# A change to a kernel

A Trainium2 kernel in raw Bass. Each change is traced through the code before it is run; then its result is given, and at the end why.

## The inputs

From the reference program:

~~~python
D_MODEL = 1024
BATCH = 1
SEQ = 256
DEPTH = 2
HEAD_DIM = 64
EPS = 1e-6
SWA_Q_HEADS = 8
SWA_KV_HEADS = 2
SWA_GROUP = SWA_Q_HEADS // SWA_KV_HEADS
WINDOW = 128
BLOCK = 128
SWA_WIDTH = SWA_Q_HEADS * HEAD_DIM
KV_WIDTH = SWA_KV_HEADS * HEAD_DIM
SSM_WIDTH = D_MODEL // 2
SSM_GROUP_CH = 16
SSM_GROUPS = SSM_WIDTH // SSM_GROUP_CH
SSM_STATE = 64
DT_MIN = 0.001
DT_MAX = 0.1
EVEN_IN = SWA_WIDTH + 2 * KV_WIDTH + SSM_WIDTH
EVEN_MIX = SWA_WIDTH + SSM_WIDTH
SB_HEADS = D_MODEL // HEAD_DIM
SB_WIDTH = SB_HEADS * HEAD_DIM
SB_BLOCK = 128
D_FF = -(-8 * D_MODEL // (3 * 256)) * 256
N_EVEN = (DEPTH + 1) // 2
N_ODD = DEPTH // 2
DEPTH_2 = 1
M_HEADS = 4
M_HEAD_DIM = 128
M_WIDTH = M_HEADS * M_HEAD_DIM
CONV_W = 4
CHUNK = 128
A_HEADS = 8
A_HEAD_DIM = 64
A_WIDTH = A_HEADS * A_HEAD_DIM
DIL_PATTERNS = ((128, 1), (512, 4), (2048, 16))
N_BUCKETS = 32
MAX_DISTANCE = 2048
MIX_WIDTH = M_WIDTH + A_WIDTH
IN_COLS = 3 * M_WIDTH + 2 * M_HEADS + 3 * A_WIDTH
PEER_HEADS = 8
def setup_inputs(seed=0):
    out = dict(first_inputs(seed))
    for name, value in second_inputs(seed + 1).items():
        if name != "x":
            out[name + "_2"] = value
    return out
def setup_inputs(seed=0):
    import zlib
    import numpy as np
    out = dict(_drawn_inputs(seed))
    spreads = {}
    factors = {'even_norm': 7.186,
     'q_norm': 8.0,
     'k_norm': 8.0,
     'sinks': 4.777,
     'ssm_a_re': 8.0,
     'ssm_b_re': 3.072,
     'ssm_b_im': 3.118,
     'ssm_c_re': 3.052,
     'ssm_c_im': 3.043,
     'ssm_b_glu': 8.0,
     'odd_norm': 4.078,
     'norm1_g_2': 4.67,
     'conv_b_2': 6.433,
     'ig_b_2': 200.0,
     'mh_norm_g_2': 8.0,
     'skip_m_2': 8.0,
     'qn_g_2': 8.0,
     'kn_g_2': 8.0,
     'norm2_g_2': 8.0,
     'w_query_2': 5.814,
     'sub_keys1_2': 5.986,
     'sub_keys2_2': 5.9,
     'expert_u_2': 6.449,
     'expert_v_2': 5.792}
    for name, (base, spread) in spreads.items():
        noise = np.random.default_rng([zlib.crc32(name.encode()), seed]).standard_normal(out[name].shape)
        drawn = base * np.exp(spread * noise) if base else spread * noise
        out[name] = __import__('jax').numpy.asarray(drawn.astype(out[name].dtype))
    for name, factor in factors.items():
        out[name] = (out[name] * factor).astype(out[name].dtype)
    return out
~~~

## The kernel

This version passes the check below. Parts that the changes do not touch are left out, as marked.

~~~python
from contextlib import ExitStack
import numpy as np
import concourse.bass as bass
from concourse import mybir
P = 128
D = 1024
T = 256
NT = T // P
KC = D // P
RING = 3
UNROLL = 2 * RING
FC = 2816 // P
# ... lines 13 to 23 left out
HALF = NE1 // 2
# ... lines 25 to 55 left out
NORM_BANKS = [(0, 1, 2, 3)] + [(5, 7, 0, 1)] * 3 + [(6, 7, 0, 1), (6, 7, 0, 1)]
# ... lines 57 to 65 left out
def strip_names():
    names = []
    def mlp(n):
        names.extend([(n, "gate", 0), (n, "up", 0)])
        for c in range(1, FC):
            names.extend([(n, "gate", c), (n, "up", c), (n, "down", c - 1)])
# ... lines 72 to 117 left out
def build(nc, A, out):
    with ExitStack() as ctx:
# ... lines 120 to 138 left out
        tokens_r = sb("tokens_r", [P, TOKENS_AT + KC * 2 * T], F32R)
# ... lines 140 to 152 left out
        ps = ctx.enter_context(nc.psum_tensor("ps", [P, 8, 512], F32))
# ... lines 154 to 323 left out
        hT_high = sem("hT_high")
        hT_low = sem("hT_low")
# ... lines 326 to 432 left out
        def norm_at(i, c):
            bank = NORM_BANKS[i][c // 2]
            return ps[:, bank, (c % 2) * T:(c % 2 + 1) * T]
        def in_bank(n):
            return (6, 7, 0, 1, 2, 3)[n]
        def up_bank(e):
            return (4, 5, 2)[e % 3] if e < HALF else 5 - e % 2
# ... lines 440 to 445 left out
        def by_head(bank, a):
            return ps[:, bank, a * P:(a + 1) * P].rearrange("p (g x) -> p g x", g=4)[:, :, 0:4].rearrange(
# ... lines 448 to 464 left out
            tokens = A["x"].rearrange("b (a p) d -> p (b a) d", p=P)
            for a in range(NT):
                small_load(sp, "x%d" % a, x_s[:, a, :], tokens[:, a, :])
            for n in range(RING):
                sp.dma_start(ring[:, n, :], A["strips"][n]).then_inc(strip_landed[n], 16)
            small_load(sp, "ssm", e_BC.rearrange("p a b c d -> p (a b c d)"), A["ssm_bc"])
            small_load(sp, "ssm", e_B.rearrange("p a b c -> p (a b c)"), A["ssm_b"])
            small_load(sp, "const", const[:, N_FIRST:], A["const"][:, N_FIRST:])
            rounds = NS // RING
            with sp.Fori(1, rounds) as i:
                for j in range(RING):
                    sp.wait_ge(low_ready, RING * i + (j + 1 - RING))
                    sp.dma_start(ring[:, j, :], A["strips"][RING * i + j]).then_inc(strip_landed[j], 16)
            for n in range(rounds * RING, NS):
                sp.wait_ge(low_ready, n + 1 - RING)
                sp.dma_start(ring[:, n % RING, :], A["strips"][n]).then_inc(strip_landed[n % RING], 16)
            result = out.rearrange("b (a p) d -> p (b a) d", p=P)
            for a in range(NT):
                for b in range(2):
                    sp.wait_ge(x_ready, 4 * (len(NORMS) - 1) + 2 * a + b + 1)
                    cols = slice(b * 512, (b + 1) * 512)
                    sp.dma_start(result[:, a, cols], x_s[:, a, cols]).then_inc(out_done, 16)
            sp.wait_ge(out_done, 64)
        @block.tensor
        def _(pe):
            def split(n, i=None):
                pe.wait_ge(high_ready, n + 1 if i is None else UNROLL * i + (n + 1))
                return w_hi[:, n % RING, :], w_lo[:, n % RING, :], n, i
            def low_halves(w):
                n, i = w[2:]
                pe.wait_ge(low_ready, n + 1 if i is None else UNROLL * i + (n + 1))
            def mm3(out, l_hi, l_lo, r_hi, r_lo, start, stop, **kw):
                pe.matmul(out, l_hi, r_hi, start=start, stop=False, **kw)
                pe.matmul(out, l_lo, r_hi, start=False, stop=False, **kw)
                return pe.matmul(out, l_hi, r_lo, start=False, stop=stop, **kw)
            def input_ready(fresh, c):
                if fresh is not None:
                    pe.wait_ge(hT_low, KC * fresh + c + 1)
            def high_input_ready(fresh, c):
                if fresh is not None:
                    pe.wait_ge(hT_high, KC * fresh + c + 1)
            def strip_fm(out, w, fresh=None, x=hT):
                for c in range(KC):
                    input_ready(fresh, c)
                    cols = slice(c * P, (c + 1) * P)
                    pe.matmul(out, w[0][:, cols], x[:, c, 0, :], start=c == 0, stop=False)
                    pe.matmul(out, w[0][:, cols], x[:, c, 1, :], start=False, stop=False)
                low_halves(w)
                for c in range(KC):
                    mm = pe.matmul(out, w[1][:, c * P:(c + 1) * P], x[:, c, 0, :], start=False,
                                   stop=c == KC - 1)
                mm.then_inc(strip_done, 1)
            def strip_two(outs, ws, fresh, x=hT):
                for c in range(KC):
                    cols = slice(c * P, (c + 1) * P)
                    high_input_ready(fresh, c)
                    pe.matmul(outs[0], ws[0][0][:, cols], x[:, c, 0, :], start=c == 0, stop=False)
                    if c == 0:
                        low_halves(ws[0])
                    pe.matmul(outs[0], ws[0][1][:, cols], x[:, c, 0, :], start=False, stop=False)
                    pe.matmul(outs[1], ws[1][0][:, cols], x[:, c, 0, :], start=c == 0, stop=False)
                low_halves(ws[1])
                for c in range(KC):
                    pe.matmul(outs[1], ws[1][1][:, c * P:(c + 1) * P], x[:, c, 0, :], start=False, stop=False)
                for out, w in zip(outs, ws):
                    for c in range(KC):
                        input_ready(fresh, c)
                        mm = pe.matmul(out, w[0][:, c * P:(c + 1) * P], x[:, c, 1, :], start=False,
                                       stop=c == KC - 1)
                    mm.then_inc(strip_done, 1)
            def wide_high(bank, w, chunks, fresh=None):
                for c in chunks:
                    input_ready(fresh, c)
                    mm = pe.matmul(bank, w[0][:, c * P:(c + 1) * P], hT[:, c].rearrange("p s t -> p (s t)"),
                                   start=c == 0, stop=False, skip_group_check=True)
                return mm
            def strip_wide(bank, w, fresh=None, late=0):
                wide_high(bank, w, range(KC - late), fresh)
                low_halves(w)
                for c in range(KC):
                    mm = pe.matmul(bank[:, 0:T], w[1][:, c * P:(c + 1) * P], hT_hi[:, c, :], start=False,
                                   stop=c == KC - 1, skip_group_check=True)
                if late:
                    mm = wide_high(bank, w, range(KC - late, KC))
                mm.then_inc(strip_done, 1)
            def strip_pair(banks, ws, fresh):
                first, second = banks
                for c in range(KC):
                    cols = slice(c * P, (c + 1) * P)
                    high_input_ready(fresh, c)
                    pe.matmul(first[:, 0:T], ws[0][0][:, cols], hT_hi[:, c, :], start=c == 0, stop=False,
                              skip_group_check=True)
                    if c == 0:
                        low_halves(ws[0])
                    pe.matmul(first[:, 0:T], ws[0][1][:, cols], hT_hi[:, c, :], start=False,
                              stop=c == KC - 1, skip_group_check=True)
                    pe.matmul(second[:, 0:T], ws[1][0][:, cols], hT_hi[:, c, :], start=c == 0, stop=False,
                              skip_group_check=True)
                low_halves(ws[1])
                for c in range(KC):
                    pe.matmul(second[:, 0:T], ws[1][1][:, c * P:(c + 1) * P], hT_hi[:, c, :], start=False,
                              stop=c == KC - 1, skip_group_check=True)
                for bank, w in zip(banks, ws):
                    for c in range(KC):
                        input_ready(fresh, c)
                        mm = pe.matmul(bank[:, T:2 * T], w[0][:, c * P:(c + 1) * P], hT_lo[:, c, :],
                                       start=False, stop=c == KC - 1, skip_group_check=True)
                    mm.then_inc(strip_done, 1)
            nproj = [0]
            def proj_bank():
                m = nproj[0]
                nproj[0] += 1
                if m >= 2:
                    pe.wait_ge(evac, m - 1)
                return 4 + m % 2
            def proj_fm(name, fresh=None, x=hT):
                w = split(AT[name])
                strip_fm(ps[:, proj_bank(), 0:T], w, fresh, x)
            def proj_two(names, fresh, x=hT):
                ws = [split(AT[name]) for name in names]
                strip_two([ps[:, proj_bank(), 0:T] for name in names], ws, fresh, x)
            def values(j):
                w = split(AT[("odd", "v", j)])
                def times(a, b, x, part, stop=False):
                    return pe.matmul(ps[:, VALUE_BANKS[2 * a + b], :], x[:, j, a * P:(a + 1) * P],
                                     w[part][:, 512 * b:512 * b + 512], start=j == 0 and x is hT_hi and part == 0,
                                     stop=stop)
                if j == KC - 1:
                    input_ready(2, j)
                    low_halves(w)
                    for a in range(NT):
                        for b in range(2):
                            times(a, b, hT_hi, 0)
                            times(a, b, hT_lo, 0)
                            mm = times(a, b, hT_hi, 1, True)
                        if a == 0:
                            mm.then_inc(v_half, 1)
                else:
                    high_input_ready(2, j)
                    for part in range(2):
                        if part:
                            low_halves(w)
                        for a in range(NT):
                            for b in range(2):
                                times(a, b, hT_hi, part)
                    input_ready(2, j)
                    for a in range(NT):
                        for b in range(2):
                            mm = times(a, b, hT_lo, 0)
                mm.then_inc(strip_done, 1)
            def proj_tm_pair(name, g, between=None):
                b = proj_bank()
                for half in range(2):
                    if half and between is not None:
                        between()
                    w = split(AT[name + (2 * g + half,)])
                    for a in range(NT):
                        for c in range(4):
                            cols, tok = slice(c * T, (c + 1) * T), slice(a * P, (a + 1) * P)
                            o = ps[:, b, a * T:(a + 1) * T]
                            pe.matmul(o, hT_hi[:, 4 * half + c, tok], w[0][:, cols],
                                      start=half == 0 and a == 0 and c == 0, stop=False, skip_group_check=True)
                            pe.matmul(o, hT_lo[:, 4 * half + c, tok], w[0][:, cols], start=False, stop=False,
                                      skip_group_check=True)
                    low_halves(w)
                    for a in range(NT):
                        for c in range(4):
# ... lines 632 to 699 left out
            def head_sums(sq, chunks, bank):
                for a in range(NT):
                    for c in range(chunks):
                        mm = pe.matmul(ps[:, bank, 16 * a:16 * a + 16], sq[:, c, a * P:(a + 1) * P],
                                       k("head_sel", 16 * c, 16 * c + 16), start=(c == 0), stop=(c == chunks - 1))
                mm.then_inc(sq_summed, 1)
            def head_rows(sq, bank):
                for c in range(8):
                    g = c % 4
                    mm = pe.matmul(ps[32 * g:32 * g + 32, bank, 0:T], k("pair_sel", 32 * (c // 4), 32 * (c // 4) + 32),
                                   sq[:, c, :], start=(c < 4), stop=(c >= 4), skip_group_check=True)
                mm.then_inc(sq_summed, 1)
            def heads_turned(sums, bank):
                for a in range(NT):
                    mm = pe.transpose(ps[:, bank, a * P:(a + 1) * P], sums[:, a * P:(a + 1) * P], ident)
                mm.then_inc(sq_turned, 1)
            def key_spread(head, first, chunks, bank):
                for c in range(chunks):
                    for a in range(NT):
                        for g in range(2):
# ... lines 720 to 722 left out
                            mm = pe.matmul(ps[g * HD:(g + 1) * HD, bank + c // 2, cols:cols + P], wide, ident,
# ... lines 724 to 875 left out
            def mlp(n, name):
                base = AT[(name, "gate", 0)]
                def gate_up(strip, bank, i=None):
                    strip_wide(ps[:, bank, :], split(strip, i), late=1)
                    strip_wide(ps[:, bank + 2, :], split(strip + 1, i))
# ... lines 881 to 898 left out
            def odd():
                def query_key(j, n, fresh=None):
                    strip_fm(ps[:, odd_bank(j, n), 0:T], split(AT[("odd", "qk"[n], j)]), fresh)
# ... lines 902 to 1008 left out
                    mm.then_inc(qkm_done, 1)
                proj_fm(("mix", "z", 0))
                proj_fm(("mix", "z", 1))
                for h in range(MH):
                    pe.wait_ge(qkm_out, h + 1)
                    pe.matmul(ps[:, h, 0:T], m_km[:, h, 0:P], m_qm[:, h, :], start=True, stop=True)
                    pe.matmul(ps[:, h, T:3 * P], m_km[:, h, P:T], m_qm[:, h, P:T], start=True,
                              stop=True).then_inc(st_done, 1)
                proj_fm(("mix", "z", 2))
                proj_fm(("mix", "z", 3))
                pe.wait_ge(evac, GATE_EVAC + 15)
                pe.wait_ge(cols_out, 1)
                for h in range(MH):
                    pe.wait_ge(s_ready, h + 1)
                    vh = m_vm[:, :, h * P:(h + 1) * P]
                    o = ps[:, 6 + h // 2, (h % 2) * T:(h % 2 + 1) * T]
                    pe.matmul(o, vh[:, 0, :], m_s[:, h, 0:T], start=(h % 2 == 0), stop=False,
                              skip_group_check=True)
                    pe.matmul(o[:, P:T], vh[:, 1, :], m_s[:, h, T:3 * P], start=False, stop=True,
                              skip_group_check=True).then_inc(num_done, 1)
                for h in range(MH):
                    pick = k("all_sel", MH * h, MH * h + MH)
                    pe.matmul(ps[0:MH, 0, 0:T], pick, m_s[:, h, 0:T], start=(h == 0), stop=False,
                              skip_group_check=True)
                    mm = pe.matmul(ps[0:MH, 0, P:T], pick, m_s[:, h, T:3 * P], start=False,
                                   stop=(h == MH - 1), skip_group_check=True)
                mm.then_inc(num_done, 1)
                proj_tm_pair(("mix", "va"), 0)
                pe.wait_ge(hm_sq, 1)
                pe.wait_ge(hm_used, 1)
                for h in range(MH):
                    mm = pe.matmul(ps[0:MH, 6, 0:T], k("all_sel", MH * h, MH * h + MH), m_dn[:, h, :],
                                   start=(h == 0), stop=(h == MH - 1))
                mm.then_inc(hm_summed, 1)
                pe.wait_ge(probs, 3)
                for n in range(NH):
                    if n >= 4:
                        pe.wait_ge(pT_out, NH + n - 3)
                    for b in range(3):
                        mm = pe.transpose(ps[:, n % 4, b * P:(b + 1) * P], m_S[:, n, b * P:(b + 1) * P], ident)
                    mm.then_inc(pT_done, 1)
                proj_tm_pair(("mix", "va"), 1)
                pe.wait_ge(rs_ready, 3)
                for h in range(MH):
                    pe.matmul(ps[:, 6 + h // 2, (h % 2) * T:(h % 2 + 1) * T],
                              k("head_row", h * P, (h + 1) * P)[0:MH], m_row[0:MH, 9, :], start=True,
                              stop=True).then_inc(hm_wide, 1)
                pe.wait_ge(evac, nproj[0])
                pe.wait_ge(pT_out, 2 * NH)
                for n, (jq, half, jk, vc) in enumerate(MIX_HEADS):
                    j = n // 2
                    o = ps[HD * half:HD * half + HD, 4 + j // 2, (j % 2) * T:(j % 2 + 1) * T]
                    pe.matmul(o, m_va[:, 0, vc:vc + HD], m_PT[:, n, 0:T], start=(j % 2 == 0), stop=False,
                              skip_group_check=True)
                    mm = pe.matmul(o[:, P:T], m_va[:, 1, vc:vc + HD], m_PT[:, n, T:3 * P], start=False,
                                   stop=True, skip_group_check=True)
                    if n % 2:
                        mm.then_inc(pv_done, 1)
                out_rows(2, "mix", range(KC))
            def peer():
                first = nproj[0]
                def key_scores(s):
                    pe.wait_ge(evac, first + s + 1)
                    if s >= 2:
                        pe.wait_ge(key_out, s - 1)
                    for a in range(NT):
                        mm = pe.matmul(ps[:, 2 + s % 2, a * P:(a + 1) * P],
                                       r_q[:, s % 3, a * P:(a + 1) * P],
                                       keys_s[:, s % 2, (s // 2) * P:(s // 2 + 1) * P],
                                       start=True, stop=True)
                    mm.then_inc(key_done, 1)
                proj_two([("peer", "q", 0), ("peer", "q", 1)], 5, r_x)
                widen_scale(5)
                for s in range(2, 2 * PH):
                    proj_fm(("peer", "q", s), None, r_x)
                    if s == 2:
                        small_wait(pe, "keys")
                        pe.wait_ge(scale_ready, len(SCALED_OUT))
                    key_scores(s - 2)
                key_scores(2 * PH - 2)
# ... lines 1089 to 1095 stand in the diff
                        pe.wait_ge(up_sum, UNROLL * i + (e + 1 - behind))
                    elif e >= behind:
# ... lines 1098 to 1104 stand in the diff
                    pe.wait_ge(onehot_ready, count(1))
                    pe.wait_ge(gate_free, count(1))
                    for q in range(4):
                        for part in range(2):
                            mm = pe.matmul(ps[:, 6 + g % 2, q * HALF:(q + 1) * HALF],
                                           oh_second[:, g % 3, q * P:(q + 1) * P],
                                           oh_gate[:, g % 3, (2 * q + part) * HALF:(2 * q + part + 1) * HALF],
# ... lines 1112 to 1121 stand in the diff
                    if e == rest:
                        pe.wait_ge(route_ready, 1)
                        for n in range(3):
                            for a in range(NT):
                                mm = pe.transpose(ps[:, 6 + n // 2, (n % 2) * T + a * P:(n % 2) * T + (a + 1) * P],
                                                  xn[:, 0, n * T + a * P:n * T + (a + 1) * P], ident)
                        mm.then_inc(eT_done, 1)
                def pair_behind(half, e, i=None):
                    if e % 2:
                        scatter(half, e - 1, i)
                        scatter(half, e, i)
                def ahead(half, e):
                    if e % 2 == 0:
                        scatter(half, e)
# ... lines 1136 to 1142 stand in the diff
                    ahead(0, e)
                base = AT[("peer", "v", 0)]
                def down(e, i=None):
                    w = split(base + e, i)
                    pe.wait_ge(ff_ready, 2 * FC + e + 1 if i is None else UNROLL * i + (2 * FC + e + 1))
                    rows(w, a_hi[:, e % 2, :], a_lo[:, e % 2, :], e == 0 and i is None, e == NV - 1)
                def down_and_gate(e, i):
                    down(e, i)
                    pair_behind(1, e, i)
                for e in range(UNROLL):
                    down_and_gate(e, None)
                with pe.Fori(1, HALF // UNROLL) as i:
                    for e in range(UNROLL):
                        down_and_gate(e, i)
                for e in range(rest, HALF):
                    down(e)
                    ahead(1, e)
                def product(i, bank, a, b, first, last):
                    at, cols = slice(a * P, (a + 1) * P), slice(b * 512, (b + 1) * 512)
                    pe.matmul(ps[:, bank, :], s_hi[:, i % 2, at], b_hi[:, i % 2, cols], start=first, stop=False)
                    pe.matmul(ps[:, bank, :], s_lo[:, i % 2, at], b_hi[:, i % 2, cols], start=False, stop=False)
                    return pe.matmul(ps[:, bank, :], s_hi[:, i % 2, at], b_lo[:, i % 2, cols], start=False,
                                     stop=last)
                def pair(i):
                    first, last = i == 0, i == PAIRS - 1
                    pe.wait_ge(pair_high, 6 * (i + 1))
                    pe.wait_ge(pair_low, 6 * i + 5)
                    product(i, 4, 0, 0, first, last)
                    product(i, 0, 2, 1, False, False)
                    product(i, 2, 3, 6, False, False)
                    pe.wait_ge(pair_low, 6 * (i + 1))
                    product(i, 7, 6, 4, first, last)
                    product(i, 5, 4, 3, first, last)
                    product(i, 6, 5, 5, first, last)
                    product(i, 1, 7, 2, False, False).then_inc(pair_done, 1)
                for n in range(HALF, HALF + LEAD):
                    down(n)
                for i in range(PAIRS):
                    pair(i)
                    for n in range(BETWEEN):
                        down(HALF + LEAD + BETWEEN * i + n)
            for n, (name, body) in enumerate([("even", even), ("mlp0", lambda: mlp(0, "mlp0")),
                                              ("odd", odd), ("mlp1", lambda: mlp(1, "mlp1")),
                                              ("mix", mix), ("peer", peer)]):
                norm(n)
                body()
        @block.scalar
        def _(sc):
            small_load(sc, "first", const[:, 0:N_FIRST], A["const"][:, 0:N_FIRST])
            small_load(sc, "param", param[:, :], A["param"])
            ch = Chain(sc, act_chain)
            nproj = [0]
            split = [0]
            def high(n, i=None):
                sc.wait_ge(strip_landed[n % RING], 16 * (n // RING + 1) if i is None
                           else 32 * i + 16 * (n // RING + 1))
                if i is not None:
                    sc.wait_ge(strip_done, UNROLL * i + (n + 1 - RING))
                elif n >= RING:
                    sc.wait_ge(strip_done, n + 1 - RING)
                sc.activation(w_hi[:, n % RING, :], ring[:, n % RING, :], ACT.Copy).then_inc(high_ready, 1)
            def high_to(n):
                for m in range(split[0], min(n + 1, NS)):
                    high(m)
                split[0] = max(split[0], n + 1)
            def mix_split(i, mixT, js, slots=range(KC)):
                for j in js:
                    sc.activation(hT_hi[:, slots[j], :], mixT[:, j, :], ACT.Copy).then_inc(mix_high, 1)
            def norm(i):
                if i == 0:
                    small_wait(sc, "first")
                first = 0 if i == 0 else AT[LASTS[i - 1]] + 1
                ch.add(sc.activation(stat[:, 6:7], k("eps"), ACT.Sqrt))
                if i:
                    high_to(first + 1)
                def parts():
                    for c in range(KC):
                        sc.wait_ge(turned, KC * i + 2 * (c // 2) + 2)
                        sc.activation(r_x[:, c, 0, :] if i == 5 else hT_hi[:, c, :], norm_at(i, c), ACT.Copy,
                                      scale=prm(NORMS[i], c, c + 1)).then_inc(hT_high, 1)
# ... lines 1223 to 1577 left out
            def peer():
# ... lines 1579 to 1607 left out
                def rest_out(e, i=None):
                    n = base + e
                    sc.wait_ge(strip_done, n + 1 if i is None else UNROLL * i + (n + 1))
                    sc.activation(up_rest[e % 2], ps[:, up_bank(e), T:2 * T], ACT.Copy).then_inc(up_half, 1)
# ... lines 1612 to 1723 left out
        def _(ve):
# ... lines 1725 to 2006 left out
            def mlp(n, name):
                base = AT[(name, "gate", 0)]
                def scaled(part, bank):
                    return tt(f_wide[:, part], ps[:, bank, :].rearrange("p (s t) -> p s t", s=2),
# ... lines 2011 to 2322 left out
            def peer():
# ... lines 2324 to 2341 left out
                def up_add(e, i=None):
# ... lines 2343 to 2345 left out
                    tt(dst, ps[:, up_bank(e), 0:T], up_rest[e % 2], ALU.add).then_inc(up_sum, 1)
# ... lines 2347 to 2454 left out
                up = AT[("peer", "u", 0)]
                base = AT[("peer", "v", 0)]
                def gates_first(g, i):
                    for n in range(2):
                        low(up + OWN_LOWS + g + n, i)
# ... lines 2460 to 2547 left out
                ve.wait_ge(low_ready, up + OWN_LOWS)
# ... lines 2549 to 2553 left out
                low(up + OWN_LOWS + rest)
                up_add(HALF + rest)
                low(up + OWN_LOWS + rest + 1)
# ... lines 2557 to 2561 left out
                low(up + OWN_LOWS + rest + 2)
# ... lines 2563 to 2613 left out
        def _(po):
# ... lines 2615 to 2626 left out
            lows(("mlp0", "gate", 0), ("mlp0", "up", 0))
# ... lines 2628 to 2634 left out
            lows(("mlp1", "gate", 0), ("mlp1", "up", 0))
# ... lines 2636 to 2686 left out
def _layout(v):
# ... lines 2688 to 2709 left out
    for n in range(2):
        for c in range(FC):
            put((f"mlp{n}", "gate", c), cols(f["ffn_w_gate"][n], P * c + ar(P)))
            put((f"mlp{n}", "up", c), cols(f["ffn_w_up"][n], P * c + ar(P)))
# ... lines 2714 to 2789 left out
~~~

## The check

Each version is built for the chip and then run in the instruction-level simulator with its race detector on. The run must end, and the outputs must be finite and agree with the reference within bounds. A version can fail by a data race, a semaphore race, a deadlock, NaN or inf, wrong values, a read of memory that it has not written, or a refusal by the build. The simulator fills memory that was never written with NaN and refuses most reads of bytes that still belong to an earlier tile.

## Change 1, to the kernel above

~~~diff
--- before.py
+++ after.py
@@ -1089,7 +1089,7 @@
                 key_scores(2 * PH - 1)
                 pe.wait_ge(evac, nproj[0])
                 base = AT[("peer", "u", 0)]
-                def up(e, i=None):
+                def up(e, i=None, late=0):
                     w = split(base + e, i)
                     behind = 3 if e < HALF else 2
                     if i is not None:
@@ -1098,7 +1098,7 @@
                         pe.wait_ge(up_sum, e + 1 - behind)
                     if e == 2 and i is None:
                         pe.wait_ge(key_out, 2 * PH)
-                    strip_wide(ps[:, up_bank(e), :], w, 6 if e == 0 and i is None else None)
+                    strip_wide(ps[:, up_bank(e), :], w, 6 if e == 0 and i is None else None, late)
                 def scatter(half, g, i=None):
                     at = HALF * half + g
                     count = lambda v: at + v if i is None else UNROLL * i + (at + v)
@@ -1112,10 +1112,10 @@
                                            start=(part == 0), stop=(part == 1))
                     mm.then_inc(spread, 1)
                 for e in range(UNROLL):
-                    up(e)
+                    up(e, None, (2, 1, 0)[e % 3])
                 with pe.Fori(1, HALF // UNROLL) as i:
                     for e in range(UNROLL):
-                        up(e, i)
+                        up(e, i, (2, 1, 0)[e % 3])
                 rest = HALF // UNROLL * UNROLL
                 for e in range(rest, HALF):
                     up(e)
@@ -1136,7 +1136,7 @@
                         scatter(half, e + 1)
                 with pe.Fori(0, HALF // UNROLL) as i:
                     for u in range(UNROLL):
-                        up(HALF + u, i)
+                        up(HALF + u, i, 1 - u % 2)
                         pair_behind(0, u, i)
                 for e in range(rest, HALF):
                     up(HALF + e)
~~~

### Trace

1. The hunks, in diff order.
 - `up` gains `late=0`.
 - `up` passes `late` on to `strip_wide`, which touches its PSUM bank, `w_hi`, `w_lo`, `hT`, `low_ready`, `hT_low` and `strip_done`.
 - The first-half unrolled calls and the first Fori pass `(2, 1, 0)[e % 3]`, on banks 4, 5, 2.
 - The second-half Fori passes `1 - u % 2`, on banks `5 - e % 2`.
 - No tile, shape or semaphore is added.

2. Chunk coverage. With `late=2`, `wide_high(bank, w, range(KC - late), fresh)` covers chunks 0–5. The low loop covers 0–7, and `wide_high(bank, w, range(KC - late, KC))` covers 6 and 7. With `late=1` the split is 0–6 and 7; with `late=0` it is 0–7 and nothing. Every product appears once, so only the order of summation changes.

3. Does the early stop break the sum? The low loop sets `stop=c == KC - 1` on `bank[:, 0:T]`, and the late matmuls then run with `start=False` over all 512 columns. Chunk 0 with start wrote the whole bank, so the written bits are set in both column halves. The Trainium skill's PSUM page says that stop has no observable effect and that a matmul without the first flag adds where the bit is set. `skip_group_check=True` is on every call, so this closes.

4. Does `strip_done` fire early? For `late>0`, `mm` is reassigned to the last late matmul before `mm.then_inc(strip_done, 1)`. For `late=0` it is the last low matmul. The TensorE page states that matmuls complete in program order, so the increment covers both reads of `w_hi` and all writes of the bank. The slot guard in `high`, `strip_done >= n + 1 - RING`, and the wait in `rest_out` keep their meaning.

5. Could the earlier `low_halves(w)` deadlock? It waits for `low_ready >= n + 1`, the same value as before, one or two wide matmuls sooner. The late matmuls hold no wait and no increment, so no other engine can need them before that low half. The set of dependencies is the same, and no cycle arises.

6. Indices. In the first half, e = 0..5 gives late 2, 1, 0, 2, 1, 0, with waits offset by `UNROLL * i` as before; the remainder uses 0. In the second half, u = 0..5 gives 1, 0, 1, 0, 1, 0, and `HALF + u` cannot equal 0, so no fresh wait is involved. `up_sum` is waited on before `strip_wide`, so bank reuse is still guarded.

7. Freshness at e = 0, i None. `fresh` is 6 and late is 2. `input_ready` waits for `hT_low` 49 to 54. Formerly it reached 56. The low loop then reads `hT_hi` chunks 6 and 7, and the late call has no `fresh`, so it reads hi and lo of 6 and 7. Two explicit waits, 55 and 56, are gone. Is another order present?

8. Before this strip the tensor engine has run `pe.wait_ge(evac, nproj[0])`, which covers all sixteen query projections. `key_scores` has waited on `key_out` up to 14. `split` waits for `high_ready` on strip `base`, and `low_halves` waits for `low_ready` on the same strip before any read of chunk 6 or 7. These waits cover increments from other engines late in the query phase. The Trainium skill gives strict FIFO for Scalar and Vector, and GpSimd is FIFO per core. A set-6 write that stands in its engine's program before the evacuation, high or low awaited here is therefore ordered. The lines that write set 6 of `hT` are left out, so its place cannot be confirmed.

9. Later strips need no fresh wait of their own if strip 0 is ordered. They follow on the same engine, as the passing version's e ≥ 1 does. In that version, though, strip 0 had waited for 56. If step 8's order were missing, strip 0 could read stale chunks, which would be a race.

10. Weighing. Sums, stop flags, increments, banks and dependencies hold. The riskiest new access is strip 0's read of `hT` chunks 6 and 7. The lines that stand for its order are `pe.wait_ge(evac, nproj[0])` and `low_halves(w)`, after sixteen projections in which the split of `hT` has room to finish. A data race remains the one serious alternative. The forecast leans, narrowly, to a pass.

Verdict before the run: it passes the check (chance of passing: 54 in 100).

### Result

The version failed with a data race.

~~~text
RaceCondition: Single-core race (core 0)
READ(tokens_r) without proper synchronization with prior op WRITE(tokens_r) which is DVE instruction #1024, but this READ is only synchronized with DVE instructions through #1001.
Prior Instruction I-9767 : DVE TensorTensor wait:S[hT_high]>=56 out=[dt.float32r@tokens_r_set+3344:[[4112, 128], [1, 256]]] in=[dt.float32@ps_set+512:[[4096, 128], [1, 256]], dt.float32@tokens_r_set+3088:[[4112, 128], [1, 256]]] op=AluOpType.subtract  update:S[hT_low]++1
Current Instruction I-4321 :  PE Matmult out=[dt.float32@ps_set+2048:[[4096, 128], [1, 512]]] in=[dt.float32r@tokens_r_set+3088:[[4112, 128], [1, 512]], dt.float32r@w_hi_set+2816:[[3072, 128], [1, 128]]] start_tensor_calc=False stop_tensor_calc=False tile_size=(128, 128) tile_position=(0, 0) 
~~~

## Trying a fix

Step 7 found it: strip 0's late `wide_high` has no `fresh`. Row 4112 less 4096 leaves 16, so offset 3088 is chunk 6 and DVE #1024 writes its low half at 3344. Step 8's other waits reach only #1001. The late call needs `hT_low` 55 and 56.

~~~diff
--- before.py
+++ after.py
@@ -546,5 +546,5 @@
                                    stop=c == KC - 1, skip_group_check=True)
                 if late:
-                    mm = wide_high(bank, w, range(KC - late, KC))
+                    mm = wide_high(bank, w, range(KC - late, KC), fresh)
                 mm.then_inc(strip_done, 1)
             def strip_pair(banks, ws, fresh):
~~~

Passing `fresh` restores the waits for 55 and 56 directly before chunks 6 and 7; callers with `fresh` None are unchanged. The low loop still reads `hT_hi` chunks 6 and 7 before those waits. The DVE write had already waited for `hT_high` 56, and no earlier report named those reads, so they are likely ordered by other waits. A hidden race there is the main risk; a deadlock is unlikely, because the passing version made the same waits earlier. Chance of passing: 88 in 100.

The patched version passed the check.

The run confirms the patch, though it was not run on a chip. It cures the fault: both late waits return, and every moved chunk stays late. "Step 8's other waits reach only #1001" is too narrow: #1001 is how far all of the tensor engine's waits reach, the one for 54 included. Which other waits order the `hT_hi` reads of chunks 6 and 7 cannot be told from the printed lines, as the forecast's "likely" admits.

## Why change 1 failed

The deciding rule is from the Trainium skill's overview: engines run independently unless a semaphore joins them. Before the change, one `wide_high` over all eight chunks called `input_ready` before each of them, so each low half was awaited before its read. A chip could be harmed too, since the matmul may read stale low halves; not run there.

The trace in hindsight. Step 7 found the two missing waits, and step 9 named the consequence. Step 8 went wrong in weighing "These waits cover increments from other engines late in the query phase" as an order. FIFO helps only if the set-6 write precedes the awaited increment on its own engine, and the step admitted that this "cannot be confirmed".

Step 10 then leaned on elapsed work, "has room to finish", for a narrow pass; time is not synchronization.

The printed code pointed the other way: `input_ready(fresh, c)` is the printed wait on these low halves, `up` gives `fresh` 6 to its first strip alone, and the late call drops it. The line `ve.wait_ge(low_ready, up + OWN_LOWS)` also shows the Vector engine itself waiting on `low_ready`, so reaching the count for strip `base` need not mean that Vector has progressed.

The high halves are a separate matter: the patched version still reads `hT_hi` chunks 6 and 7 before the late waits, and its run raised no race.

Steps 2, 3, 4 and 6 hold. Step 5 is right that no deadlock arises, but two of its statements are false. The last late matmul does carry an increment, `mm.then_inc(strip_done, 1)`, as step 4 says, and the set of dependencies is not the same, because strip 0 loses two `hT_low` waits. Step 10 repeats the second error when it says that dependencies hold.

To carry over. When a reordering moves some chunks of a loop into a second call, check that the per-chunk readiness argument goes with them. Count the order that a removed cross-engine wait gave as lost unless a specific increment ordered after the write is shown to be awaited before the read, directly or through a chain of waits on other engines.
